# A change to a kernel

A Trainium2 kernel in raw Bass. Each change is traced through the code before it is run; then its result is given, and at the end why.

## The inputs

From the reference program:

~~~python
D_MODEL = 1024
BATCH = 1
SEQ = 256
DEPTH = 2
GRID_W = 64
CTX_LEN = 256
NORM_EPS = 1e-6
RW_HEAD_DIM = 64
RW_DIM = D_MODEL // 2
RW_HEADS = RW_DIM // RW_HEAD_DIM
RW_LORA_W = 32
RW_LORA_A = 32
RW_LORA_G = 96
RW_GN_EPS = 64e-5
RW_COLS = 3 * RW_DIM + 2 * RW_LORA_W + 2 * RW_LORA_A + RW_LORA_G
RW_SPLITS = (RW_DIM, 2 * RW_DIM, 3 * RW_DIM, 3 * RW_DIM + 2 * RW_LORA_W, 3 * RW_DIM + 2 * RW_LORA_W + 2 * RW_LORA_A)
MB_HEAD_DIM = 64
MB_DIM = D_MODEL // 2
MB_HEADS = MB_DIM // MB_HEAD_DIM
MB_GROUPS = 2
MB_STATE = 128
MB_CONV = 5
MB_CHUNK = 128
MB_XBC = MB_DIM + 2 * MB_GROUPS * MB_STATE
MB_COLS = MB_DIM + MB_XBC + 2 * MB_HEADS
MB_SPLITS = (MB_DIM, MB_DIM + MB_XBC)
MIX_IN = RW_COLS + MB_COLS
MIX_OUT = RW_DIM + MB_DIM
NA_HEAD_DIM = 64
NA_HEADS = D_MODEL // NA_HEAD_DIM
NA_KH = 8
NA_KW = 16
NA_QB = 16
NA_KB = 32
D_FF = 2816
N_EXPERTS = 8
TOP_K = 2
CONV_WIDTH = 3
D_CONV = 512
N_DIFF_HEADS = 4
DIFF_QK_DIM = 64
DIFF_V_DIM = 128
N_FOURIER_GROUPS = 8
def setup_inputs(seed=0):
    out = dict(first_inputs(seed))
    for name, value in second_inputs(seed + 1).items():
        if name != "x":
            out[name + "_2"] = value
    return out
def setup_inputs(seed=0):
    import zlib
    import numpy as np
    out = dict(_drawn_inputs(seed))
    spreads = {}
    factors = {'rw_w_up': 5.039,
     'rw_k_k': 2.896,
     'rw_k_a': 2.956,
     'rw_gn_w': 5.097,
     'rw_gn_b': 19.76,
     'mb_conv_b': 4.258,
     'mb_d': 4.603,
     'mb_norm_w': 2.811,
     'na_rpb': 27.257,
     'moe_router_b': 17.977,
     'ctx_2': 3.707,
     'ada_b_2': 5.807,
     'lambda_qk_2': 8.0,
     'subln_g_2': 8.0}
    for name, (base, spread) in spreads.items():
        noise = np.random.default_rng([zlib.crc32(name.encode()), seed]).standard_normal(out[name].shape)
        drawn = base * np.exp(spread * noise) if base else spread * noise
        out[name] = jnp.asarray(drawn.astype(out[name].dtype))
    for name, factor in factors.items():
        out[name] = (out[name] * factor).astype(out[name].dtype)
    return out
~~~

## The kernel

This version passes the check below. Parts that the changes do not touch are left out, as marked.

~~~python
import math
from contextlib import ExitStack
import numpy as np
import concourse.bass as bass
from concourse import mybir
F32 = mybir.dt.float32
ALU = mybir.AluOpType
ACT = mybir.ActivationFunctionType
AX = mybir.AxisListType
P = 128
D = 1024
KT = D // P
TC = 256
TL = 256
T = TC + TL
NCH = T // P
CTX, LAT = slice(0, TC), slice(TC, T)
SEQS = (CTX, LAT)
# ... lines 19 to 171 left out
    def did(self, engine, *names):
        self.count[engine] = self.count.get(engine, 0) + 1
        for name in names:
            assert (engine, name) not in self.values, (engine, name)
            self.values[engine, name] = self.count[engine]
        return 1
    def at(self, engine, name):
        return 1 if self.known is None else self.known[engine, name]
# ... lines 180 to 186 left out
def build(nc, w, out, counts, stop="end"):
    did, at, now = counts.did, counts.at, counts.now
    PE, AC, VE = "tensor", "scalar", "vector"
    PEM, ACM, VEM = "tensor, experts", "scalar, experts", "vector, experts"
    slots, first = plan_slots(w)
    with ExitStack() as ctx:
# ... lines 193 to 216 left out
        arena = sb("arena", 15872)
# ... lines 218 to 232 left out
        pe_done, act_done, vec_done = sem("pe_done"), sem("act_done"), sem("vec_done")
# ... lines 234 to 241 left out
        UNITS = [(d, step if d == 0 else step ^ 1, pg)
# ... lines 243 to 267 left out
        v_, k_, r_ = cut(arena, 2048, 4, T), cut(arena, 4160, 4, T), cut(mix_t, 2048, 4, T)
# ... lines 269 to 272 left out
        kk = cut(arena, 11328, 4, T)
# ... lines 274 to 295 left out
        ar = [take(m, 2, 256) for m in ("ym", "ring 2")]
# ... lines 297 to 345 left out
        which, w_pick, info = cut(small, 444, EXTRA, 16), cut(small, 524, EXTRA, 16), small[:, 604:620]
# ... lines 347 to 493 left out
        def _(pe):
# ... lines 495 to 598 left out
            for c in range(NCH):
                cs_ = slice(c * P, c * P + P)
                if c >= 2:
                    pe.wait_ge(vec_done, at(VE, ("bt", c - 2)))
                turned(("xt", c), lambda m: xb[:, m, cs_], 2 + c % 2)
                turned(("bt", c), lambda m: xb[:, 4 + m, cs_], 4 + c % 2, 2)
            for g in range(2):
                for c in range(NCH):
                    cs_ = slice(c * P, c * P + P)
                    i = mm(bank[g][:, c * P:c * P + P], xb[:, 4 + g, cs_], xb[:, 6 + g, cs_],
# ... lines 609 to 619 left out
            for d in range(2):
                for step in range(NCH):
                    c = step if d == 0 else step ^ 1
                    cs_ = slice(c * P, c * P + P)
# ... lines 624 to 639 left out
                    if u == 6:
                        pe.wait_ge(vec_done, at(VE, ("mods", 1)))
                        pe.wait_ge(act_done, at(AC, ("kk sq", 3)))
# ... lines 643 to 645 left out
                        i.then_inc(pe_done, did(PE, "kk sums"))
                    if u:
                        pe.wait_ge(vec_done, at(VE, ("unit", u - 1)))
                    if step:
                        for g in range(2):
                            i = mm(bank[3][:, 256 * g:256 * g + 256], xb[:, 6 + g, cs_],
# ... lines 652 to 655 left out
                    for h in range(8):
                        i = mm(bank[2][:, h * HD:h * HD + HD], mt[:, h, :],
                               xdt[:, c, h * HD:h * HD + HD], start=True, stop=True,
                               skip_group_check=True)
                    i.then_inc(pe_done, did(PE, ("y diag", u)))
                    pe.wait_ge(vec_done, at(VE, ("xd2", u)))
                    for g in range(2):
                        i = mm(bank[4][:, 256 * g:256 * g + 256], bt[:, c, g * P:g * P + P],
                               xd2[:, 256 * g:256 * g + 256], start=True, stop=True,
                               skip_group_check=True)
                    i.then_inc(pe_done, did(PE, ("states", u)))
                    u += 1
            pe.wait_ge(vec_done, at(VE, "kk var"))
            ada_turned(2)
            pe.wait_ge(vec_done, at(VE, ("shift", 8)))
            rkv_tile(9)
            pe.wait_ge(vec_done, at(VE, "kk rstd"))
            for j in range(4):
                mm(bank[j], const("heads")[32 * j:32 * j + 32, :], kk_var[32 * j:32 * j + 32, :],
                   start=True, stop=True).then_inc(pe_done, did(PE, ("kk", j)))
            rkv_tile(10)
            pe.wait_ge(vec_done, at(VE, ("mods", 2)))
            rkv_tile(11)
            def upwards(n):
                if n:
                    pe.wait_ge(vec_done, at(VE, ("w0", 1, n - 1)))
                    pe.wait_ge(act_done, at(AC, ("ic", 1, n - 1)))
                else:
                    pe.wait_ge(up_in, 4 * 16)
                    pe.wait_ge(act_done, at(AC, "tanh"))
                    pe.wait_ge(vec_done, at(VE, ("kk", 3)))
                ns = slice(n * P, n * P + P)
                for d in range(2):
                    ws, as_ = slice(32 * d, 32 * d + 32), slice(64 + 32 * d, 96 + 32 * d)
                    mm(bank[d], llw[ws, ns], upw[ws, :], start=True, stop=True
                       ).then_inc(pe_done, did(PE, ("w", d, n)))
                    mm(bank[2 + d], upw[as_, ns], llw[as_, :], start=True, stop=True
                       ).then_inc(pe_done, did(PE, ("ic", d, n)))
            upwards(0)
            rkv_tile(12)
            upwards(1)
            pe.wait_ge(vec_done, at(VE, ("shift", 9)))
            rkv_tile(13)
            upwards(2)
            upwards(3)
            pe.wait_ge(vec_done, at(VE, "ym end"))
            pe.wait_ge(vec_done, at(VE, ("shift", 12)))
            pe.wait_ge(vec_done, at(VE, ("w0", 1, 3)))
            for j in range(4):
                turned(("ym turned", j), lambda m: ym[:, m, j * P:j * P + P], LATE_BANKS[0][j])
            pe.wait_ge(act_done, at(AC, ("ic", 1, 3)))
            pe.wait_ge(vec_done, at(VE, ("shift", 13)))
            for c in range(NCH):
                turned(("vt", c), lambda m: v_[:, m, c * P:c * P + P], LATE_BANKS[1][c])
            pe.wait_ge(act_done, at(AC, "lg"))
            for j in range(4):
                pe.wait_ge(act_done, at(AC, ("norm ym", j)))
                mm(bank[LATE_BANKS[0][j]], gup[0:96, j * P:j * P + P], llg[0:96, :], start=True, stop=True
                   ).then_inc(pe_done, did(PE, ("gate", j)))
            for j in range(4):
                pe.wait_ge(act_done, at(AC, ("vt", j)))
                pe.wait_ge(vec_done, at(VE, ("rk", j)))
                mm(bank[LATE_BANKS[1][j]], const("head"), kdka[:, j, :], start=True, stop=True
                   ).then_inc(pe_done, did(PE, ("rk", j)))
            def decays(u):
                d, c, pg = UNITS[u]
                if u == 0:
                    pe.wait_ge(vec_done, at(VE, "bonus"))
                    pe.wait_ge(act_done, at(AC, ("gate", 3)))
                    pe.wait_ge(act_done, at(AC, ("sig", 1, 3)))
                for jj in range(2):
                    j = 2 * pg + jj
                    mm(bank[jj][:, 0:258], sig[d][:, c, j * P:j * P + P],
                       const("decay_f" if d == 0 else "decay_b", 258), start=True, stop=True
                       ).then_inc(pe_done, did(PE, ("decays", u, jj)))
            def by_token(u):
                pe.wait_ge(vec_done, at(VE, ("kh", u)))
                for m in range(4):
                    i = nc.tensor.transpose(bank[5][:, m * P:m * P + P],
                                            (bh if m < 2 else kh)[:, m % 2, :], ident)
                i.then_inc(pe_done, did(PE, ("bkt", u)))
            def grams(u):
                pe.wait_ge(act_done, at(AC, ("bkt", u)))
                for jj in range(2):
                    for banks, src in (((6, 1), bh), ((0, 5), kh)):
                        for q in range(2):
                            hp = slice(64 * q, 64 * q + 64)
                            i = mm(bank[banks[q]][:, 256 * jj:256 * jj + 256], src[hp, jj, :],
                                   ar[u % 2][hp, jj, :], start=True, stop=True, skip_group_check=True)
                i.then_inc(pe_done, did(PE, ("grams", u)))
            def grams_a(u):
                pe.wait_ge(vec_done, at(VE, ("bb", u, 1)))
                for jj in range(2):
                    for q in range(2):
                        hp = slice(64 * q, 64 * q + 64)
                        i = mm(bank[(6, 1)[q]][:, P * jj:P * jj + P], ar[u % 2][hp, jj, 0:P],
                               bh[hp, jj, :], start=True, stop=True, skip_group_check=True)
                i.then_inc(pe_done, did(PE, ("A", u)))
            def two(b, o, lhs, rhs):
                for m in range(2):
                    i = mm(bank[b][:, o + P * m:o + P * m + P], lhs[:, m, :], rhs[:, m, :],
                           start=True, stop=True, skip_group_check=True)
                return i
            def squared(name, u, p, i):
                two(POWER_BANK[p], 0, half_of(ED, i, p, 1), half_of(ED, i, p, 0)
                    ).then_inc(pe_done, did(PE, (name, u, p)))
            def grown(name, u, p, by, i, halves=(0,)):
                t_ = half_of(TD, i, p, 0)
                for half in halves:
                    ins = two(GROW_BANK[p], 256 * half, *((t_, by) if half else (by, t_)))
                ins.then_inc(pe_done, did(PE, (name, u, p)))
            def squares(u):
                pe.wait_ge(vec_done, at(VE, ("D0", u)))
                for p in range(2):
                    squared("E2", u, p, 0)
            def bridge(u, lv, p):
                if p == 0:
                    pe.wait_ge(vec_done, at(VE, ("bm", u, lv)))
                pe.wait_ge(vec_done, at(VE, (("T8 turned", u, p), ("Tm turned", u, 0, p), ("Tm", u, 1, p))[lv]))
                two(POWER_BANK[p], 0, bm[lv][:, 2 * p:2 * p + 2, :], half_of(TD, 1 - lv % 2, p, 1)
                    ).then_inc(pe_done, did(PE, ("Z", u, lv, p)))
            def merged(u, lv, p):
                pe.wait_ge(act_done, at(AC, ("Z", u, lv, p)))
                z = zt[:, 2 * p:2 * p + 2, :]
                grown(("Tm", lv), u, p, z, 1 - lv % 2, ((0,), (0, 1), (1,))[lv])
            decays(0)
            by_token(0)
            grams(0)
            grams_a(0)
            squares(0)
            for u, (d, c, pg) in enumerate(UNITS):
                last = u + 1 == len(UNITS)
                if not last:
                    decays(u + 1)
                pe.wait_ge(vec_done, at(VE, ("T1", u)))
                for p in range(2):
                    pe.wait_ge(act_done, at(AC, ("E2", u, p)))
                    grown("T2", u, p, half_of(ED, 1, p, 0), 0)
                    pe.wait_ge(vec_done, at(VE, ("E2 turned", u, p)))
                    squared("E4", u, p, 1)
                for p in range(2):
                    pe.wait_ge(act_done, at(AC, ("E4", u, p)))
                    pe.wait_ge(vec_done, at(VE, ("T2", u, p)))
                    grown("T4", u, p, half_of(ED, 0, p, 0), 1)
                    pe.wait_ge(vec_done, at(VE, ("E4 turned", u, p)))
                    squared("E8", u, p, 0)
                if not last:
                    by_token(u + 1)
                for p in range(2):
                    pe.wait_ge(act_done, at(AC, ("E8", u, p)))
                    pe.wait_ge(vec_done, at(VE, ("T4", u, p)))
                    grown("T8", u, p, half_of(ED, 1, p, 0), 0)
                if not last:
                    grams(u + 1)
                for p in range(2):
                    bridge(u, 0, p)
                for p in range(2):
                    merged(u, 0, p)
                pe.wait_ge(vec_done, at(VE, ("sin", u)))
                if not last:
                    pe.wait_ge(vec_done, at(VE, ("kb", u + 1, 0)))
                for jj in range(2):
                    mm(bank[0][:, P * jj:P * jj + P], ar[u % 2][:, jj, 0:P],
                       sin_[u % 2][:, jj, :], start=True, stop=False,
                       skip_group_check=True)
                    for q in range(2):
# ... lines 822 to 831 left out
                if not last:
# ... lines 833 to 837 left out
                if not last:
                    pe.wait_ge(vec_done, at(VE, ("kb", u + 1, 1)))
                for jj in range(2):
                    mm(bank[5][:, P * jj:P * jj + P], ar[u % 2][:, jj, P:2 * P],
# ... lines 842 to 856 left out
                if not last:
# ... lines 858 to 1154 left out
            outputs_back().then_inc(pe_done, did(PE, "back last"))
# ... lines 1156 to 1284 left out
            for g in range(KT):
                if g >= 2:
                    pe.wait_ge(act_done, at(AC, ("fm", g - 2)))
                for c in range(2):
                    for part in range(2):
                        i = mm(bank[4 + g % 2][:, 0:TL], fab[:, c, g, part * P:part * P + P],
                               dft[part][:, c, :], start=(c + part == 0), stop=(c + part == 2))
# ... lines 1292 to 1296 left out
        def _(ac):
# ... lines 1298 to 1370 left out
            def own(n):
# ... lines 1372 to 1376 left out
                else:
                    dst = llw if j == 12 else (r_, k_, v_)[j // 4][:, j % 4, :]
# ... lines 1379 to 1384 left out
            for u in range(8):
# ... lines 1386 to 1390 left out
                if 2 <= u < 6:
                    ac.wait_ge(vec_done, at(VE, ("shift", u)))
                    act(kk_sq[u - 2], k_[:, u - 2, :], ACT.Square, scale=col("rw_k_k", u - 2)
                        ).then_inc(act_done, did(AC, ("kk sq", u - 2)))
# ... lines 1395 to 1398 left out
            ac.wait_ge(vec_done, at(VE, "kk var"))
            act(kk_var, kk_var, ACT.Sqrt).then_inc(act_done, did(AC, "kk root"))
# ... lines 1401 to 1452 left out
            def bridge_out(u, lv):
                for p in range(2):
                    ac.wait_ge(pe_done, at(PE, ("Z", u, lv, p)))
                    copy(("Z", u, lv, p), zt[:, 2 * p:2 * p + 2, :], cut(bank[POWER_BANK[p]], 0, 2, P))
# ... lines 1457 to 1459 left out
            for u in range(len(UNITS)):
                last = u + 1 == len(UNITS)
                if not last:
# ... lines 1463 to 1465 left out
                if not last:
# ... lines 1467 to 1474 left out
                if not last:
# ... lines 1476 to 1482 left out
            def first_parts(ns):
                for n in ns:
# ... lines 1485 to 1487 left out
                    for s in range(2):
                        copy(("first part", n, s), sums[n % SUMS][:, s, :], chunk[2 * n % CHUNKS][:, 0, :],
# ... lines 1490 to 1647 left out
        def _(ve):
# ... lines 1649 to 1681 left out
            def residual(name, j, src, gate, seqs):
                for s in seqs:
                    part = src[:, SEQS[s]] if len(seqs) == 2 else src
                    V.scalar_tensor_tensor(hT[:, j, SEQS[s]], part, mod(*gate, j, s), hT[:, j, SEQS[s]],
# ... lines 1686 to 1711 left out
            def products_by_partition(ns):
                for n in ns:
                    b = LATER[n // ADA][0]
                    for k in range(KT):
# ... lines 1716 to 1718 left out
                        for s in range(2 if k else 0):
                            dst, cond = sums[n % SUMS][:, s, :], csil[:, b, k, s:s + 1]
                            if k == 1:
                                ve.wait_ge(act_done, at(AC, ("first part", n, s)))
# ... lines 1723 to 1725 left out
                            ins.then_inc(vec_done, did(VE, ("chunk", i) if k % 4 == 3 and s
                                                       else ("later part", n, k, s)))
            def columns_out(g):
# ... lines 1729 to 1733 left out
                for c in range(4):
# ... lines 1735 to 1740 left out
                    V.tensor_tensor(dst, src, add.rearrange("p (m t) -> p m t", t=4), ALU.add
                                    ).then_inc(vec_done, did(VE, ("later", of) if c == 3 else ("later part", of, c)))
# ... lines 1743 to 1753 left out
            def shift(n):
# ... lines 1755 to 1758 left out
                else:
                    rows_, prev, next_ = slice(0, P), col("mu_prev", j), col("mu_next", j)
                    dst = llw if j == 12 else (r_, k_, v_)[j // 4][:, j % 4, :]
# ... lines 1762 to 1771 left out
            for j in range(8):
# ... lines 1773 to 1776 left out
                for tap in range(1, 5):
                    name = ("conv", j) if tap == 4 else ("conv part", j, tap)
# ... lines 1779 to 1805 left out
            for d in range(2):
# ... lines 1807 to 1810 left out
                for step in range(NCH):
                    c = step if d == 0 else step ^ 1
                    last = P - 1 if d == 0 else 0
# ... lines 1814 to 1821 left out
                    for half in range(2):
                        tot = cut(bank[half], 0, 4, P)[:, :, last]
                        V.tensor_tensor(dcs[:, 4 * half:4 * half + 4], tot,
                                        cs[:, c, d, 4 * half:4 * half + 4], ALU.subtract
                                        ).then_inc(vec_done, did(VE, ("dcs part", u, half)))
# ... lines 1827 to 1837 left out
                    if u == 7:
                        ve.wait_ge(pe_done, at(PE, "kk sums"))
                        op("kk var", V.tensor_scalar(kk_var, bank[6], 1e-24, None, ALU.max))
# ... lines 1841 to 1844 left out
                    else:
                        op(("y", u), V.tensor_tensor(ym[:, c, :], ym[:, c, :], bank[2], ALU.add))
                    if step:
                        if step == 1 and d == 0:
                            ve.wait_ge(act_done, at(AC, "ecs"))
                        op(("off", u), V.tensor_tensor(
                            cut(dec_t, 0, 8, HD), cut(bank[3], 0, 8, HD),
                            wide(ecs[:, c, d, :][:, :, None], 8, HD), ALU.mult))
                        op(("y2", u), V.tensor_tensor(ym[:, c, :], ym[:, c, :], dec_t[:, 0:512], ALU.add))
                        op(("st", u), V.tensor_tensor(cut(st_m, 0, 8, HD), cut(st_m, 0, 8, HD),
                                                      wide(etot[:, :, None], 8, HD), ALU.mult))
                        ve.wait_ge(pe_done, at(PE, ("states", u)))
                        op(("unit", u), V.tensor_tensor(st_m, st_m, bank[4], ALU.add))
                    else:
                        ve.wait_ge(pe_done, at(PE, ("states", u)))
                        op(("unit", u), V.tensor_copy(st_m, bank[4]))
                    u += 1
            ve.wait_ge(act_done, at(AC, "kk root"))
            op("kk rstd", V.reciprocal(kk_var, kk_var))
            ada_out(2)
            scales([1])
            tmp = cut(mix_t, 0, NCH, RW)
            for c in range(NCH):
                op(("dx", c), V.tensor_tensor(cut(tmp[:, c, :], 0, 8, HD), cut(xt[:, c, :], 0, 8, HD),
                                              wide(row("mb_d", 8)[:, :, None], 8, HD), ALU.mult))
            op("ym 1", V.tensor_tensor(ym, ym, tmp, ALU.add))
            op("ym 2", V.tensor_tensor(ym, ym, zg, ALU.mult))
            shift(9)
            for j in range(4):
                ve.wait_ge(pe_done, at(PE, ("kk", j)))
                op(("kk", j), V.scalar_tensor_tensor(kk[:, j, :], k_[:, j, :], col("rw_k_k", j), bank[j],
                                                     ALU.mult, ALU.mult))
            op("ym sq", V.tensor_tensor(tmp, ym, ym, ALU.mult))
            op("ym ss", V.tensor_reduce(small[:, 416:424], cut(mix_t, 0, 8, 256), AX.X, ALU.add))
            op("ss_m", V.tensor_scalar(small[:, 416:424], small[:, 416:424], 1.0 / 256, RMS_EPS,
                                       ALU.mult, ALU.add))
            shift(10)
            def w0(n):
                for d in range(2):
                    ve.wait_ge(pe_done, at(PE, ("w", d, n)))
                    V.tensor_tensor(sig[d][:, n, :], bank[d], w0row[:, RW * d:RW * d + RW], ALU.add
                                    ).then_inc(vec_done, did(VE, ("w0", d, n)))
            def keyed(j):
                for d in range(2):
                    ve.wait_ge(act_done, at(AC, ("kd 0", d, j)))
                    V.tensor_tensor(kd[d][:, j, :], kd[d][:, j, :], k_[:, j, :], ALU.mult
                                    ).then_inc(vec_done, did(VE, ("kd", d, j)))
                    V.tensor_tensor(ic[d][:, j, :], ic[d][:, j, :], kk[:, j, :], ALU.mult
                                    ).then_inc(vec_done, did(VE, ("b", d, j)))
            def keys_by_query(j):
                ve.wait_ge(vec_done, at(VE, ("b", 1, j)))
                op(("rk 0", j), V.tensor_scalar(kdka[:, j, :], kd[0][:, j, :], col("rw_r_k", j), None, ALU.mult))
                op(("rk 1", j), V.scalar_tensor_tensor(kdka[:, j, :], kd[1][:, j, :], col("rw_r_k", 4 + j),
                                                       kdka[:, j, :], ALU.mult, ALU.add))
                op(("rk", j), V.tensor_tensor(kdka[:, j, :], kdka[:, j, :], r_[:, j, :], ALU.mult))
            w0(0)
            shift(11)
            ve.wait_ge(act_done, at(AC, "rs_m"))
            op("rs_m", V.reciprocal(small[:, 416:424], small[:, 424:432]))
            flat = ym.rearrange("p c (g n) -> p (c g) n", g=2)
            V.tensor_tensor(flat, flat, wide(small[:, 416:424][:, :, None], 8, 256), ALU.mult
                            ).then_inc(vec_done, did(VE, "ym end"))
            w0(1)
            shift(12)
            keyed(0)
            w0(2)
            keyed(1)
            shift(13)
            w0(3)
            keyed(2)
            keyed(3)
            for j in range(4):
                keys_by_query(j)
            for j in range(4):
                ve.wait_ge(pe_done, at(PE, ("rk", j)))
                V.tensor_tensor(bonus[:, j, :], bank[LATE_BANKS[1][j]], v_[:, j, :], ALU.mult
                                ).then_inc(vec_done, did(VE, "bonus" if j == 3 else ("bonus", j)))
            op("state 0", V.memset(state, 0.0))
            def decayed(u, part):
                d, c, pg = UNITS[u]
# ... lines 1925 to 1940 stand in the diff
                                        ).then_inc(vec_done, did(VE, ("sin", u) if jj else ("sin 0", u)))
            def masked(u, q):
                m_t = const("lower" if UNITS[u][0] else "upper", 256)
                ve.wait_ge(pe_done, at(PE, ("grams", u)))
                for name, b, dst in (("bb", (6, 1)[q], bb), ("kb", (0, 5)[q], kb)):
                    V.tensor_tensor(dst[u % 2][:, 2 * q:2 * q + 2, :], cut(bank[b], 0, 2, 256),
                                    wide(m_t[:, None, :], 2, 256), ALU.mult
                                    ).then_inc(vec_done, did(VE, (name, u, q)))
            def masked_a(u, q):
                m_a = const("upper" if UNITS[u][0] else "lower")
                ve.wait_ge(pe_done, at(PE, ("A", u)))
                V.tensor_tensor(dm[u % 2][:, 2 * q:2 * q + 2, :], cut(bank[(6, 1)[q]], 0, 2, P),
                                wide(m_a[:, None, :], 2, P), ALU.mult
                                ).then_inc(vec_done, did(VE, ("dm", u, q)))
            diag = wide(const("diag16")[:, None, None, :], 2, 2, P)
            eye = wide(ident[:, None, None, :], 2, 2, P)
            def whole(t, i, half):
                return t[i].rearrange("p q (f m n) -> p q f m n", f=2, m=2)[:, :, half]
            def heads(t):
                return t.rearrange("p (q m) n -> p q m n", q=2)
            def diagonal(u, part):
                if part == 0:
                    ve.wait_ge(vec_done, at(VE, ("bb", u, 1)))
                    V.tensor_tensor(whole(ED, 0, 0), heads(bb[u % 2][:, :, 0:P]), diag, ALU.mult
                                    ).then_inc(vec_done, did(VE, ("E0", u)))
                if part == 1:
                    ve.wait_ge(vec_done, at(VE, ("dm", u, 1)))
                    op(("D0", u), V.tensor_tensor(whole(ED, 0, 1), heads(dm[u % 2]), diag, ALU.mult))
                    V.tensor_tensor(whole(TD, 0, 0), whole(ED, 0, 1), eye, ALU.add
                                    ).then_inc(vec_done, did(VE, ("T1", u)))
            def power_turned(name, u, p, i):
                ve.wait_ge(act_done, at(AC, (name, u, p)))
                V.transpose(ED[i][:, p, 256:512], ED[i][:, p, 0:256]
                            ).then_inc(vec_done, did(VE, (name + " turned", u, p)))
            def grown(name, u, p, i, before):
                ve.wait_ge(vec_done, before)
                ve.wait_ge(pe_done, at(PE, (name, u, p)))
                V.tensor_tensor(TD[1 - i][:, p, 0:256], TD[i][:, p, 0:256], bank[GROW_BANK[p]][:, 0:256], ALU.add
                                ).then_inc(vec_done, did(VE, (name, u, p)))
            def inverse_turned(name, u, p, i, before):
                ve.wait_ge(vec_done, before)
                V.transpose(TD[i][:, p, 256:512], TD[i][:, p, 0:256]).then_inc(vec_done, did(VE, name))
            def merged(u, lv, p, before):
                ve.wait_ge(vec_done, before)
                ve.wait_ge(pe_done, at(PE, (("Tm", lv), u, p)))
                o, e = ((0, 256), (0, 512), (256, 512))[lv]
                i = 1 - lv % 2
                V.tensor_tensor(TD[1 - i][:, p, o:e], TD[i][:, p, o:e], bank[GROW_BANK[p]][:, o:e], ALU.add
                                ).then_inc(vec_done, did(VE, ("Tm", u, lv, p)))
# ... lines 1990 to 1996 stand in the diff
            for q in range(2):
                masked_a(0, q)
            diagonal(0, 0)
# ... lines 2000 to 2030 stand in the diff
                    merged(u, 1, p, at(VE, ("Tm turned", u, 0, p)))
                if not last:
                    for q in range(2):
                        masked_a(u + 1, q)
                    diagonal(u + 1, 0)
                for p in range(2):
# ... lines 2037 to 2042 stand in the diff
                op(("s sum", u), V.tensor_tensor(stt_, sin_[u % 2], cut(bank[6], 0, 2, P), ALU.add))
                for jj in range(2):
                    V.scalar_tensor_tensor(state[:, 4 * d + 2 * pg + jj, :], stt_[:, jj, :],
                                           ex[u % 2][:, jj, 257:258], const("head"), ALU.mult, ALU.mult
                                           ).then_inc(vec_done, did(VE, ("state 1" if jj else "state 0", u)))
                ve.wait_ge(pe_done, at(PE, ("y", u)))
                y_ = yt[:, c, 256 * pg:256 * pg + 256]
                if d == 0:
                    V.tensor_copy(y_, bank[5][:, 0:256]).then_inc(vec_done, did(VE, ("state", u)))
# ... lines 2052 to 2057 stand in the diff
            m_, v_h, rt_ = small[:, 32:64], small[:, 64:96], small[:, 96:128]
            op("yr sum", V.tensor_reduce(m_, yh, AX.X, ALU.add))
            op("yr mean", V.tensor_scalar(m_, m_, 1.0 / HD, None, ALU.mult))
            op("yr centre", V.tensor_tensor(yh, yh, wide(m_[:, :, None], 32, HD), ALU.subtract))
            op("yr sq", V.tensor_tensor(sq, yh, yh, ALU.mult))
            op("yr ss", V.tensor_reduce(v_h, sq, AX.X, ALU.add))
            op("yr var", V.tensor_scalar(v_h, v_h, 1.0 / HD, GN_EPS, ALU.mult, ALU.add))
            ve.wait_ge(act_done, at(AC, "yr root"))
            op("yr rstd", V.reciprocal(m_, rt_))
            op("yr norm", V.tensor_tensor(yh, yh, wide(m_[:, :, None], 32, HD), ALU.mult))
            for j in range(4):
                ve.wait_ge(act_done, at(AC, ("gn", j)))
                op(("gn bonus", j), V.tensor_tensor(mix[:, j, :], mix[:, j, :], bonus[:, j, :], ALU.add))
                V.tensor_tensor(mix[:, j, :], mix[:, j, :], gate[:, j, :], ALU.mult
                                ).then_inc(vec_done, did(VE, "o_rw" if j == 3 else ("o_rw", j)))
            ve.wait_ge(again_in, 2 * 16)
            for j in range(KT):
                ve.wait_ge(pe_done, at(PE, ("mix out", j)))
                residual("mix res", j, bank[MIX_BANKS[j % 5]], (0, 0, 2), (0, 1))
                if j >= 4:
                    products_by_partition(EARLY_PAIRS[j - 4])
            norm(1, slice(0, T))
            products_by_partition(pairs_of(1))
            for j in range(FT):
                ve.wait_ge(act_done, at(AC, ("sg", j)))
                ve.wait_ge(pe_done, at(PE, ("ffn3", "tile", j)))
                V.tensor_tensor(G[:, j, :], sg[j % 2], bank[2 * (j % 2) + 1], ALU.mult
                                ).then_inc(vec_done, did(VE, ("gu", j)))
                if j:
                    columns_out(j - 1)
                products_by_partition(pairs_of(j + 2))
            for n in range(KT):
                if n + 1 < KT:
                    products_by_partition(pairs_of(FT + n + 2))
                ve.wait_ge(pe_done, at(PE, ("ffn out", n)))
                residual("ffn res", n, bank[2 + n % 4], (0, 0, 5), (0, 1))
                columns_out(FT + n - 1)
            columns_out(FT + KT - 1)
            norm(2, slice(0, T))
            columns_out(FT + KT)
            ve.wait_ge(bias_in, 16)
            flat = rb.rearrange("p h (r k) -> p (h r) k", k=GRID_W)
            op("rb 0", V.tensor_tensor(flat, flat, wide(const("win", 64)[:, None, :], 96, 64), ALU.mult))
            op("rb", V.tensor_tensor(flat, flat, wide(const("out_win", 64)[:, None, :], 96, 64), ALU.add))
            def maxima(u):
                j, qt = NA_UNITS[u]
                i0 = (2 - 2 * qt) * GRID_W
                ve.wait_ge(pe_done, at(PE, ("s1", u)))
                for q in range(2):
                    s_lat = bank[2 * (u % 2) + q][:, LAT]
                    V.tensor_tensor(s_lat, s_lat, rb[:, 2 * j + q, i0:i0 + TL], ALU.add
                                    ).then_inc(vec_done, did(VE, ("s lat", u, q)))
                ve.wait_ge(vec_done, now(VE))
                for q in range(2):
                    V.tensor_reduce(negmax[:, u, q:q + 1], bank[2 * (u % 2) + q], AX.X, ALU.max,
                                    negate=True).then_inc(vec_done, did(VE, ("m1", u, q)))
            def output(u):
                j, qt = NA_UNITS[u]
                ve.wait_ge(pe_done, at(PE, ("o1", u)))
                V.tensor_tensor(cut(otok[:, qt, :], j * P, 2, HD), cut(bank[6], 128 * (u % 2), 2, HD),
                                wide(rsum[:, u, :][:, :, None], 2, HD), ALU.mult
                                ).then_inc(vec_done, did(VE, ("otok", u)))
            def output_turned(u):
                j, qt = NA_UNITS[u]
                ve.wait_ge(pe_done, at(PE, ("o1 turned", u)))
                V.tensor_copy(o1[:, j, qt * P:qt * P + P], bank[7][:, P * (u % 4):P * (u % 4) + P]
                              ).then_inc(vec_done, did(VE, ("o1", u)))
            n_units = len(NA_UNITS)
            maxima(0)
            for u in range(n_units):
                if u + 1 < n_units:
                    maxima(u + 1)
                ve.wait_ge(act_done, at(AC, ("exp1", u, 1)))
                op(("r1", u), V.reciprocal(rsum[:, u, :], esum[:, u, :]))
                if u >= 1:
                    output(u - 1)
                if u >= 2:
                    output_turned(u - 2)
            output(n_units - 1)
            output_turned(n_units - 2)
# ... lines 2138 to 2181 left out
            for i in range(2):
                op(("order part", i), V.tensor_tensor(cmp_[:, i], cut(const("first", 64), 0, NE, NE),
# ... lines 2184 to 2189 left out
                op(("which", i), V.scalar_tensor_tensor(which[:, i, :], order, float(i), over,
                                                        ALU.is_equal, ALU.mult))
# ... lines 2192 to 2265 left out
            ve.wait_ge(pe_done, at(PE, "back last"))
# ... lines 2267 to 2406 left out
~~~

## The check

Each version is built for the chip and then run in the instruction-level simulator with its race detector on. The run must end, and the outputs must be finite and agree with the reference within bounds. A version can fail by a data race, a semaphore race, a deadlock, NaN or inf, wrong values, a read of memory that it has not written, or a refusal by the build. The simulator fills memory that was never written with NaN and refuses most reads of bytes that still belong to an earlier tile. The race detector takes semaphore waits and drains, with what follows from them, as order. Queue order serves between TensorE's matmuls and transposes, except in the row-tile case below; on another engine it does not order a compute instruction's write after an earlier compute instruction's read, whatever the distance. It also counts as data races, when nothing orders them, two engines on one PSUM bank and 32-partition quadrant, reads included; two matmuls from different row tiles of one tiling mode into one bank and quadrant; and two Pool instructions in which different Q7 cores both read or both write the same 16 partitions, the cores being counted from each operand's start partition. A wait on an engine's compute instruction covers its earlier compute instructions. Most reads of SBUF or PSUM bytes last written under another tensor's name are refused, padding included.

## Change 1, to the kernel above

~~~diff
--- before.py
+++ after.py
@@ -1925,16 +1925,18 @@
                 js, cs_, e = slice(2 * pg, 2 * pg + 2), slice(c * P, c * P + P), ex[u % 2]
                 if part == 0:
                     ve.wait_ge(act_done, at(AC, ("ei", u, 1)))
-                    V.scalar_tensor_tensor(ar[u % 2][:, :, 0:P], kk[:, js, cs_], -1.0, e[:, :, P:2 * P],
-                                           ALU.mult, ALU.mult).then_inc(vec_done, did(VE, ("ar a", u)))
-                    V.tensor_tensor(ar[u % 2][:, :, P:2 * P], r_[:, js, cs_], e[:, :, 0:P], ALU.mult
-                                    ).then_inc(vec_done, did(VE, ("ar r", u)))
-                if part == 1:
                     V.tensor_tensor(bh, ic[d][:, js, cs_], ei, ALU.mult
                                     ).then_inc(vec_done, did(VE, ("bh", u)))
+                if part == 1:
                     V.tensor_tensor(kh, kd[d][:, js, cs_], ei, ALU.mult
                                     ).then_inc(vec_done, did(VE, ("kh", u)))
                 if part == 2:
+                    V.scalar_tensor_tensor(ar[u % 2][:, :, 0:P], kk[:, js, cs_], -1.0, e[:, :, P:2 * P],
+                                           ALU.mult, ALU.mult).then_inc(vec_done, did(VE, ("ar a", u)))
+                if part == 3:
+                    V.tensor_tensor(ar[u % 2][:, :, P:2 * P], r_[:, js, cs_], e[:, :, 0:P], ALU.mult
+                                    ).then_inc(vec_done, did(VE, ("ar r", u)))
+                if part == 4:
                     for jj in range(2):
                         V.tensor_scalar(sin_[u % 2][:, jj, :], state[:, 4 * d + 2 * pg + jj, :],
                                         e[:, jj, 256:257], None, ALU.mult
@@ -1990,7 +1992,7 @@
             def bridge_mask(u, lv):
                 off = wide(const(("off32", "off64", "off128")[lv])[:, None, :], 4, P)
                 V.tensor_tensor(bm[lv], dm[u % 2], off, ALU.mult).then_inc(vec_done, did(VE, ("bm", u, lv)))
-            for part in range(3):
+            for part in range(5):
                 decayed(0, part)
             for q in range(2):
                 masked(0, q)
@@ -2000,31 +2002,34 @@
             diagonal(0, 1)
             for p in range(2):
                 power_turned("E2", 0, p, 1)
+            for lv in range(3):
+                bridge_mask(0, lv)
             for u, (d, c, pg) in enumerate(UNITS):
                 last = u + 1 == len(UNITS)
                 grown("T2", u, 0, 0, at(VE, ("T1", u)))
                 if not last:
                     decayed(u + 1, 0)
                 power_turned("E4", u, 0, 0)
+                if not last:
+                    decayed(u + 1, 1)
                 grown("T2", u, 1, 0, at(VE, ("T1", u)))
                 power_turned("E4", u, 1, 0)
                 grown("T4", u, 0, 1, at(VE, ("T2", u, 0)))
                 if not last:
-                    decayed(u + 1, 1)
+                    decayed(u + 1, 2)
                 grown("T4", u, 1, 1, at(VE, ("T2", u, 1)))
-                bridge_mask(u, 0)
                 for p in range(2):
                     grown("T8", u, p, 0, at(VE, ("T4", u, p)))
+                    if not last and p == 0:
+                        decayed(u + 1, 3)
                     inverse_turned(("T8 turned", u, p), u, p, 1, at(VE, ("T8", u, p)))
                 if not last:
-                    decayed(u + 1, 2)
-                bridge_mask(u, 1)
+                    decayed(u + 1, 4)
                 if not last:
                     masked(u + 1, 0)
                 for p in range(2):
                     merged(u, 0, p, at(VE, ("T8", u, p)))
                     inverse_turned(("Tm turned", u, 0, p), u, p, 0, at(VE, ("Tm", u, 0, p)))
-                bridge_mask(u, 2)
                 if not last:
                     masked(u + 1, 1)
                 for p in range(2):
@@ -2037,6 +2042,7 @@
                     merged(u, 2, p, at(VE, ("Tm", u, 1, p)))
                 if not last:
                     diagonal(u + 1, 1)
+                    bridge_mask(u + 1, 0)
                     for p in range(2):
                         power_turned("E2", u + 1, p, 1)
                 ve.wait_ge(pe_done, at(PE, ("s", u)))
@@ -2052,6 +2058,9 @@
                 else:
                     V.tensor_tensor(y_, y_, bank[5][:, 0:256], ALU.add
                                     ).then_inc(vec_done, did(VE, ("state", u)))
+                if not last:
+                    bridge_mask(u + 1, 1)
+                    bridge_mask(u + 1, 2)
                 ve.wait_ge(vec_done, now(VE))
             yh = yt.rearrange("p c (h n) -> p (c h) n", n=HD)
             sq = cut(arena, 11328, 32, HD)
~~~

### Trace

Step 1. The hunks in order.
- `decayed`: five parts replace three. Part 0 is now `bh`, part 1 `kh`, part 2 `ar a`, part 3 `ar r`, part 4 `sin`. The buffers are `bh`, `kh`, `ar[u % 2]`, `sin_[u % 2]`; the inputs are `ei`, `ex`, `kk`, `r_`, `ic`, `kd`, `state`. The semaphore is `vec_done`.
- Prologue: `range(5)` in place of `range(3)`.
- Loop head: three `bridge_mask(0, lv)` are added before the loop. In the loop `decayed(u + 1, 0..4)` are spread out, and the old masks at levels 0, 1, 2 are removed. They touch `bm[lv]` and `dm[u % 2]`.
- After `diagonal(u + 1, 1)`: `bridge_mask(u + 1, 0)` is added.
- At the loop end: `bridge_mask(u + 1, 1)` and `(u + 1, 2)` are added.
No PSUM bank, shape or allocation changes. No line of the tensor or scalar engine changes.

Step 2. The vector order for one unit. Before: `ar a`, `ar r`, `bh`, `kh`, `sin`. After: `bh`, `kh`, `ar a`, `ar r`, `sin`. `vec_done` rises by one per instruction, and `at(VE, name)` is the count at that name. So a wait on `("kh", u)` used to cover both `ar` writes of unit u; now it covers `bh` and `kh` only. Which reader of `ar` relied on that?

Step 3. The tensor readers of `ar[u % 2]`. The first is `grams(u)`, with the moving operand `ar[u % 2][hp, jj, :]`, that is, all 256 columns. Its only own wait is `pe.wait_ge(act_done, at(AC, ("bkt", u)))`. Before it stands `by_token(u)` with `pe.wait_ge(vec_done, at(VE, ("kh", u)))`, and `by_token` reads only `bh`, `kh` and `ident`. The wait on `("bb", u, 1)` is in `grams_a`, which comes after `grams`, so it orders nothing here.

Step 4. The prologue by hand, u = 0. Let `bh` be value n on `vec_done`. Then `kh` is n+1, `ar a` n+2, `ar r` n+3, and the two `sin` instructions n+4 and n+5. The tensor queue runs `decays(0)`, `by_token(0)` (waits for n+1), then `grams(0)` (waits for `act_done` at `("bkt", 0)`). The scalar engine's `bkt` copy takes its data from bank 5, which follows `("bkt", 0)` on `pe_done`, which itself follows only n+1. On this chain nothing reaches n+2 or n+3.
Could an earlier wait cover it? `decays(0)` waits for `bonus`, `("gate", 3)` and `("sig", 1, 3)`, all before these writes; the `ei` that the vector engine awaits is itself downstream of the decays.
Thus `grams(0)` reads `ar[0]` with no printed wait on its two writers. In time the two vector instructions may well finish during the transposes and the copy, but that is luck, not order. The Trainium skill's overview page states that engines run in parallel and synchronise only through semaphores.

Step 5. The trip u = 0, preparing unit 1. The vector engine issues: T2(0,0), `bh`(1), E4 turned (0,0), `kh`(1), T2(0,1), E4 turned (0,1), T4(0,0), `ar a`(1), T4(0,1), T8(0,0), `ar r`(1), T8 turned (0,0), and so on.
The tensor engine issues: the E4 and E8 group, `by_token(1)`, then `grown("T8", 0, p)` after `("T4", 0, p)`, then `grams(1)`.
The wait on `("T4", 0, 1)` covers `ar a`(1), which stands before it. It does not cover `ar r`(1), which stands two instructions later. Moreover, the vector T8(0,0) waits for `pe_done` at `("T8", 0, 0)`, which the tensor engine raises just ahead of `grams(1)`. So columns 128 to 255 of `ar[1]` are being written at about the time `grams(1)` reads them, and likely after. The middle trips repeat this with `ar[u % 2]` holding unit u-2's values; the last trip, `last` true, has no next unit.

Step 6. Could the scalar engine close it? The `bkt` copy and the lines about it (1401 to 1452, 1463 to 1474) are left out. No printed line there waits for `("ar r", u)`, and such a wait would have been needless before the change, since `kh` came later. The verdict rests on the printed lines: two writers and one reader on different engines with no order between them.

Step 7. Early overwrites of `bh` and `kh`. Does `bh`(u+1) at its new place, after T2(u,0), overwrite a live operand? The readers are `by_token(u)`, `grams(u)` and `grams_a(u)`. The vector engine passed `ve.wait_ge(pe_done, at(PE, ("A", u)))` in `masked_a(u, q)` earlier; that covers all of them, so these writes are ordered.

Step 8. Overwrite of `ar[(u+1) % 2]`. Its last readers belong to unit u-1, and `ve.wait_ge(pe_done, at(PE, ("y", u)))` of trip u-1, after the printed `bank[5]` matmul with columns P to 2P, precedes. Closed by that wait. `sin_` in part 4 keeps its old place after the T8 pair, and the loop-end `ve.wait_ge(vec_done, now(VE))` covers `state`.

Step 9. The masks. `bridge_mask(0, lv)` reads `dm[0]` after `diagonal(0, 1)`, which waits for `("dm", 0, 1)`. `bridge_mask(u + 1, 0)` likewise follows `diagonal(u + 1, 1)`. Is `bm[lv]` still being read by the `Z` matmuls of unit u? The vector `merged(u, 2, p)` has waited for `pe_done` at `(("Tm", 2), u, p)`, issued after `Z` of level 2 and all lower levels; that frees all three buffers. Tensor `bridge` waits for `("bm", u, lv)`, still incremented once per name, so `did` raises no assertion. All eight units get masks: unit 0 in the prologue, units 1 to 7 from `u + 1` under `not last`.

Step 10. Deadlock. `by_token(u+1)` needs `kh`(u+1), which stands after E4 turned (u,0). That needs the scalar E4 copy of `("E4", u, 0)`, issued by the tensor engine before `by_token(u+1)`. `ar r`(u+1) needs T8(u,0), issued before `grams(u+1)`. Neither makes a cycle on printed lines. Operand shapes and memories are the moved ones unchanged, so the build has no new form to refuse.

Step 11. Weighing. The order of `ar` before `grams` came only from `kh` being last, and the reorder takes it away: for both halves at unit 0, and for the `r` half at units 1 onward. The missing order exists on every schedule and is met first at `grams(0)`. Stale or unwritten bytes and wrong values in `grams(1)` would be consequences met later. The forecast is a data race on `ar[u % 2]` between the vector writes and the tensor read.

Verdict before the run: it fails with a data race (chance of passing: 5 in 100).

### Result

The version failed with a data race.

~~~text
RaceCondition: Single-core race (core 0)
READ(arena) without proper synchronization with prior op WRITE(arena) which is DVE instruction #330, but this READ is only synchronized with DVE instructions through #329.
Prior Instruction I-17278 : DVE TensorScalarPtr out=[dt.float32@arena_set+14664:[[15872, 128], [256, 2], [1, 128]]] in=[dt.float32@arena_set+11328:[[15872, 128], [512, 2], [1, 128]], -1, dt.float32@arena_set+13504:[[15872, 128], [258, 2], [1, 128]]] op0=AluOpType.mult reverse0=False op1=AluOpType.mult reverse1=False apply_transpose=False is_tensor_scalar_addr=False is_scalar_tensor_tensor=True is_tensor_tensor_scan=False negate_second_output=False  update:S[vec_done]++1
Current Instruction I-2208 :  PE Matmult wait:S[act_done]>=136 out=[dt.float32@bank6_set:[[512, 128], [1, 256]]] in=[dt.float32@arena_set+14664:[[15872, 64], [1, 256]], dt.float32@arena_set+15176:[[15872, 64], [1, 128]]] start_tensor_calc=True stop_tensor_calc=True tile_size=(64, 128) tile_position=(0, 0) 
~~~

## Trying a fix

Step 4 found this: with `kh` at #329, `ar a` is #330, the write at 14664 that the PE read at 14664 into bank6 in `grams(0)` misses. `grams` must wait for `("ar r", u)`, which covers both halves; waiting there leaves `by_token` and the new vector order alone.

~~~diff
--- before.py
+++ after.py
@@ -737,4 +737,5 @@
             def grams(u):
                 pe.wait_ge(act_done, at(AC, ("bkt", u)))
+                pe.wait_ge(vec_done, at(VE, ("ar r", u)))
                 for jj in range(2):
                     for banks, src in (((6, 1), bh), ((0, 5), kh)):
~~~

The count at `("ar r", u)` lies past `ar a`, so both halves are ordered before `grams`. No cycle arises: `ar r` of unit u+1 needs the tensor `("T8", u, 0)`, which is issued before `grams(u + 1)`. The count of increments stays. The remaining risk is a left-out line that relied on the old place of `kh`, or other data still live under `bm` when the prologue masks are written. Both look less likely than a pass. Chance of passing: 88 in 100.

The patched version passed the check.

The run confirms that the new wait closes the race and brings neither a second fault nor a deadlock in the simulator; the patched version was not run on a chip. It cures the fault and adds no more order than needed, since each `grams` matmul reads both halves of `ar`. The whole reorder stays. What goes is the unordered overlap of `grams(u + 1)` with the vector `("T8", u, 0)` and `ar r` instructions.

## Why change 1 failed

The deciding rule is the check's: engines are ordered by waits and drains, and a wait on an engine's compute instruction covers that engine's earlier compute instructions. Before the change `kh` stood last of the four, so the wait in `by_token` protected `grams` too. On a chip the unordered access is a real hazard as well: for the next unit, `ar r` stands after a vector instruction that waits on the tensor T8 issued ahead of `grams(u + 1)`.

The trace in hindsight. The forecast was right, and Steps 2 to 4 decided it. Step 9 is false in "All eight units get masks" and "units 1 to 7": `NCH = T // P` is 4, `UNITS` runs over d, step and pg, and `yt` is filled per c and pg, so there are 2 × 4 × 2 = 16 units, and units 1 to 15 are masked in the loop. The conclusion there stands. Step 11 is false in "came only from `kh` being last" for the units after the first: before the change both `ar` writes of unit u + 1 also stood ahead of the vector `("T2", u, 1)` and `("T4", u, 1)`, and the tensor engine waits for both before `grams(u + 1)`. Only for unit 0 does the trace find no cover but the wait on `kh`. The change moved `ar r` past `("T4", u, 1)`, so that cover was lost too. The result settles Step 6's doubt: the `bkt` wait brings no order past `kh`. Step 8 rests partly on left-out lines around `("y", u)`. The passing run of the patched version bears out Steps 7 to 10 in their conclusions, and its new wait makes no cycle, since the tensor T8(u, 0) precedes `grams(u + 1)`.

To carry over. When instructions on one engine are reordered, list every other-engine wait on that engine, whether on a moved name or on one that a moved instruction has passed, and check which writes that wait still covers, and which readers relied on the ones that now come later.
